# A change to a kernel

A Trainium2 kernel in raw Bass. Each change is traced through the code before it is run; then its result is given, and at the end why.

## The inputs

From the reference program:

~~~python
D_MODEL = 1024
BATCH = 1
SEQ = 256
DEPTH = 1
POOL_WIDTH = D_MODEL // 2
POOL_WINDOWS = (2, 4, 8, 16)
N_POOL_GROUPS = 4
POOL_GROUP = POOL_WIDTH // N_POOL_GROUPS
HEAD_DIM = 64
N_Q_HEADS = (D_MODEL // 2) // HEAD_DIM
N_KV_HEADS = N_Q_HEADS // 4
Q_PER_KV = N_Q_HEADS // N_KV_HEADS
ATTN_WIDTH = N_Q_HEADS * HEAD_DIM
KV_WIDTH = N_KV_HEADS * HEAD_DIM
WINDOW = 128
BLOCK = 128
N_BUCKETS = 32
MAX_DISTANCE = 128
N_EXPERTS = 32
TOP_K = 4
D_FF = D_MODEL
SWIGLU_LIMIT = 7.0
SWIGLU_ALPHA = 1.702
RMS_EPS = 1e-5
IN_WIDTH = POOL_WIDTH + ATTN_WIDTH + 2 * KV_WIDTH + 2 * D_MODEL
SPLITS = (POOL_WIDTH,
          POOL_WIDTH + ATTN_WIDTH,
          POOL_WIDTH + ATTN_WIDTH + KV_WIDTH,
          POOL_WIDTH + ATTN_WIDTH + 2 * KV_WIDTH,
          POOL_WIDTH + ATTN_WIDTH + 2 * KV_WIDTH + D_MODEL)
kernel_name = "hybrid_pool_swa_sink_moe"
_drawn_inputs = setup_inputs
def setup_inputs(seed: int = 0) -> dict:
    key = jax.random.key(seed)
    ks = jax.random.split(key, 20)
    f32 = jnp.float32
    n = lambda k, shape, s: jax.random.normal(k, shape, f32) * s
    return {
        "x": n(ks[0], (BATCH, SEQ, D_MODEL), 1.0),
        "norm1_g": 1.0 + n(ks[1], (DEPTH, D_MODEL), 0.02),
        "w_in": n(ks[2], (DEPTH, D_MODEL, IN_WIDTH), D_MODEL ** -0.5),
        "pool_w": n(ks[3], (DEPTH, N_POOL_GROUPS, POOL_GROUP, POOL_GROUP), POOL_GROUP ** -0.5),
        "pool_scale": 1.0 + n(ks[4], (DEPTH, POOL_WIDTH), 0.02),
        "w_pool_proj": n(ks[5], (DEPTH, POOL_WIDTH, D_MODEL), POOL_WIDTH ** -0.5),
        "sinks": n(ks[6], (DEPTH, N_Q_HEADS), 1.0),
        "w_attn_proj": n(ks[7], (DEPTH, ATTN_WIDTH, D_MODEL), ATTN_WIDTH ** -0.5),
        "w_out": n(ks[8], (DEPTH, D_MODEL, D_MODEL), D_MODEL ** -0.5),
        "norm2_g": 1.0 + n(ks[9], (DEPTH, D_MODEL), 0.02),
        "w_router": n(ks[10], (DEPTH, D_MODEL, N_EXPERTS), D_MODEL ** -0.5),
        "b_router": n(ks[11], (DEPTH, N_EXPERTS), 0.01),
        "w_up": n(ks[12], (DEPTH, N_EXPERTS, D_MODEL, 2 * D_FF), D_MODEL ** -0.5),
        "b_up": n(ks[13], (DEPTH, N_EXPERTS, 2 * D_FF), 0.01),
        "w_down": n(ks[14], (DEPTH, N_EXPERTS, D_FF, D_MODEL), D_FF ** -0.5),
        "b_down": n(ks[15], (DEPTH, N_EXPERTS, D_MODEL), 0.01),
        "rel_bias": n(ks[16], (N_BUCKETS, N_Q_HEADS), 0.5),
        "final_g": 1.0 + n(ks[17], (D_MODEL,), 0.02),
    }
def setup_inputs(seed=0):
    import zlib
    import numpy as np
    out = dict(_drawn_inputs(seed))
    spreads = {}
    factors = {'sinks': 2.829, 'b_up': 8.0, 'b_down': 8.0, 'final_g': 2.871}
    for name, (base, spread) in spreads.items():
        noise = np.random.default_rng([zlib.crc32(name.encode()), seed]).standard_normal(out[name].shape)
        drawn = base * np.exp(spread * noise) if base else spread * noise
        out[name] = __import__('jax').numpy.asarray(drawn.astype(out[name].dtype))
    for name, factor in factors.items():
        out[name] = (out[name] * factor).astype(out[name].dtype)
    return out
~~~

## The kernel

This version passes the check below. Parts that the changes do not touch are left out, as marked.

~~~python
import math
from contextlib import ExitStack
import numpy as np
import concourse.bass as bass
from concourse import mybir
F32 = mybir.dt.float32
I32 = mybir.dt.int32
ALU = mybir.AluOpType
ACT = mybir.ActivationFunctionType
AX = mybir.AxisListType
P = 128
D = 1024
SEQ = 256
TT = SEQ // P
KD = D // P
POOL_WIDTH = 512
POOL_WINDOWS = (2, 4, 8, 16)
NG = len(POOL_WINDOWS)
PAD = max(POOL_WINDOWS)
HEADS, KV_HEADS, HD = 8, 2, 64
ATTN_WIDTH = HEADS * HD
KW = ATTN_WIDTH // P
WINDOW = 128
N_BUCKETS, MAX_DISTANCE = 32, 128
MASKED = -1e30
E, TOP_K = 32, 4
LIMIT, ALPHA, EPS = 7.0, 1.702, 1e-5
SLOTS = P // 2
PASSES = E // 2
ROUNDS = SEQ // SLOTS - 1
LISTED = 16
NJ, CH = 4, 512
CF = CH // 2
UNRANKED = 1024.0
NEVER = -3.0e38
R = 10
SLOT = KD * CH
LANDED = 16
BIAS_PASS = 2
C_U, C_KV, C_Q, C_GP, W_POOL, C_GPA, W_ATTN, C_GA, C_GA2, W_OUT0, W_OUT1 = range(11)
MIXER_LOADS = 11
W_IN_LOAD = [C_U, C_Q, C_KV, C_GP, C_GPA, C_GA, C_GA2]
GATE_POOL_AT = POOL_WIDTH + ATTN_WIDTH + 2 * KV_HEADS * HD
GATE_ATTN_AT = GATE_POOL_AT + D
KK, MH = 4, 2
UP_LOADS = 2 * KK
LOADS = UP_LOADS + 2 * MH
EXPERTS_AT = MIXER_LOADS
ALL_LOADS = EXPERTS_AT + PASSES * LOADS - 1
FIRST, LAST = 0, PASSES - 1
# ... lines 51 to 53 left out
def position(g, i):
    if g < LAST - 1:
        return g * LOADS + i - ((g, i) > ASIDE)
    begin, later = (LAST - 1) * LOADS - 1, g - (LAST - 1)
# ... lines 58 to 71 left out
def count_landed():
    loads = [len(range(slot, MIXER_LOADS, R)) for slot in range(R)]
    at = {}
    for g, i in ORDER:
        slot = (EXPERTS_AT + position(g, i)) % R
        if (g, i) in IN_PARTS:
            continue
        if in_pairs(g) and i % 2:
            at[g, i] = at[g, i - 1]
        else:
            loads[slot] += 1
# ... lines 83 to 97 stand in the diff
UNIT = {name: n for n, (name, _) in enumerate(UNITS)}
def t5_bucket(dist):
    max_exact = N_BUCKETS // 2
    d = np.maximum(dist, 1).astype(np.float32)
# ... lines 102 to 105 left out
def bucket_map():
    dist = 2 * WINDOW - 1 - np.arange(3 * WINDOW)
    inside = (dist >= 0) & (dist < WINDOW)
    rows = np.zeros((N_BUCKETS + 1, 3 * WINDOW), np.float32)
    rows[t5_bucket(np.clip(dist, 0, None))[inside], np.flatnonzero(inside)] = 1.0
    rows[N_BUCKETS, ~inside] = MASKED
    return rows
def hybrid_block_kernel(nc, x, norm1_g, w_in, pool_w, pool_scale, w_pool_proj, sinks, w_attn_proj,
# ... lines 114 to 119 left out
    with ExitStack() as ctx:
        def sb(name, shape, dt=F32):
            return ctx.enter_context(nc.sbuf_tensor(name, shape, dt))
        def sem(name):
            return ctx.enter_context(nc.semaphore(name))
        ring = sb("ring", [P, R, SLOT])
        bank = [ctx.enter_context(nc.psum_tensor(f"bank{i}", [P, CH], F32)) for i in range(8)]
        acc = sb("acc", [P, TT, D])
        h_buf = sb("h_buf", [P, 2 * D])
        hT = h_buf[:, :].rearrange("p (k t) -> p k t", k=KD)
# ... lines 130 to 136 left out
        mixedT = m_buf[:, :].rearrange("p (k t) -> p k t", k=KD)
# ... lines 138 to 140 left out
        pooledT = u_buf[:, 0:NG * SEQ].rearrange("p (g t) -> p g t", g=NG)
# ... lines 142 to 149 left out
        attnT = z_buf[:, :].rearrange("p (k t) -> p k t", k=KW)
# ... lines 151 to 153 left out
        swi = sb("swi", [P, 3 * CF])
# ... lines 155 to 166 left out
        ones, before = row_buf[:, 0:P], row_buf[:, P:2 * P]
        rows = row_buf[:, 0:P].rearrange("p (e s) -> p e s", e=2)
# ... lines 169 to 187 left out
        gate = sb("gate", [P, TT, E])
# ... lines 189 to 198 left out
        parts = y[:, 0:SEQ]
        g1_rows = y[0:KD, CH:CH + P]
        scores1 = ring[:, 7, 0:2048].rearrange("p (h k) -> p h k", h=HEADS)
        scores0 = ring[:, 7, 2048:3072].rearrange("p (h k) -> p h k", h=HEADS)
        band = ring[:, 8, 0:2048].rearrange("p (h k) -> p h k", h=HEADS)
        xT = ring[:, 8, 2048:4096].rearrange("p (k t) -> p k t", k=KD)
        qT = ring[:, 7, 3072:4096].rearrange("p (k t) -> p k t", k=KW)
        kT = ring[:, 9, 3072:3584].rearrange("p (k t) -> p k t", k=KV_HEADS)
        vv = ring[:, 9, 3584:3840].rearrange("p (t d) -> p t d", t=TT)
# ... lines 208 to 213 stand in the diff
        full = [sem(f"slot{i}_full") for i in range(R)]
        x_loaded = [sem("x0_loaded"), sem("x1_loaded")]
        g2_loaded, g1_turned, g1_ready, w_u_begun = sem("g2_loaded"), sem("g1_turned"), sem("g1_ready"), sem("w_u_begun")
# ... lines 217 to 229 left out
        unit_done = sem("unit_done")
# ... lines 231 to 238 left out
        w_rt_ready, deal_ready = sem("w_rt_ready"), sem("deal_ready")
        x1T_ready, x1sq_ready, x1sq_added = sem("x1T_ready"), sem("x1sq_ready"), sem("x1sq_added")
        summed = sem("summed")
# ... lines 242 to 247 stand in the diff
        up_done, cols_done = sem("up_done"), sem("cols_done")
        glu_ready, lin_ready = sem("glu_ready"), sem("lin_ready")
        sigmoid_ready, gated_ready = sem("sigmoid_ready"), sem("gated_ready")
# ... lines 251 to 270 left out
        def emptied_at(name):
            if name == "rstd_rows":
                return hT_ready, KD
            if name.startswith("outT"):
                return x1T_ready, int(name[4:]) + 5
            if name == "squares":
                return std_ready, 2 * TT
            n = UNIT[name]
            by = UNITS[n][1]
            return emptied[by], sum(b == by for _, b in UNITS[:n + 1])
        def load_at(n):
            return full[n % R], LANDED * (n // R + 1)
        up_banks, down_banks, turn_bank, gather_bank = bank[0:4], bank[4:6], bank[6], bank[7]
        last_banks = bank[6:8]
        def scatter_bank(q):
# ... lines 286 to 291 stand in the diff
        @block.sync
        def _(sp):
            def load_w_in(n, c):
                wide = min(CH, w_in_d.shape[1] - c * CH)
                sp.dma_start(ring[:, n % R, 0:KD * wide].rearrange("p (k n) -> p k n", k=KD),
                             w_in_d[:, c * CH:c * CH + wide].rearrange("(k p) n -> p k n", p=P)).then_inc(full[n % R], LANDED)
            def load_rows(n, src):
                sp.dma_start(ring[:, n % R, :].rearrange("p (k n) -> p k n", n=D),
                             src.rearrange("(k p) n -> p k n", p=P)).then_inc(full[n % R], LANDED)
            def load_expert(slot, load, pair):
                dst = ring[:, slot, :]
                if load < UP_LOADS:
                    kk, e = load // 2, load % 2
                    src = w_up_d[bass.ds(pair * 2 + e, 1)].rearrange("e (p k) n -> p (e k n)", p=P)
                    sp.dma_start(dst, src[:, kk * SLOT:(kk + 1) * SLOT]).then_inc(full[slot], LANDED)
                else:
                    m, e = (load - UP_LOADS) // 2, load % 2
                    src = w_down_d[bass.ds(pair * 2 + e, 1), m * CH:(m + 1) * CH, :].rearrange("e (p k) n -> p (e k n)", p=P)
                    sp.dma_start(dst, src).then_inc(full[slot], LANDED)
            def load_two(g, i):
                slot, e = slot_of(g, i), (i // 2) % 2
# ... lines 313 to 317 left out
                sp.dma_start(ring[:, slot:slot + 2, :].rearrange("p s n -> p (s n)"), src).then_inc(full[slot], LANDED)
            def load_half(slot, g, load, h, landed):
                part = slice(h * SLOT // 2, (h + 1) * SLOT // 2)
# ... lines 321 to 328 left out
            def load_tail():
                src = w_down_d[2 * LAST:2 * LAST + 2, CH:2 * CH, :].rearrange("e (p k) n -> p e k n", p=P)
                pieces = [(slice(0, 2), slice(0, D)), (slice(2, 3), slice(0, D)), (slice(3, 4), slice(0, CH)), (slice(3, 4), slice(CH, D))]
                for (ks, cols), landed in zip(pieces, tail_landed):
                    for e in range(2):
                        dst = ring[:, slot_of(LAST, LOADS - 2 + e), :].rearrange("p (k n) -> p k n", n=D)
                        sp.dma_start(dst[:, ks, cols], src[:, e, ks, cols]).then_inc(landed, 16)
            for t in range(TT):
                sp.dma_start(acc[:, t, :], x_d[t]).then_inc(x_loaded[t], 16)
            w_u = w_in_d[:, 0:CH].rearrange("(h k p) n -> h p k n", h=2, p=P)
            for h, landed in enumerate((w_u_begun, full[C_U])):
                sp.dma_start(ring[:, C_U, h * SLOT // 2:(h + 1) * SLOT // 2].rearrange("p (k n) -> p k n", n=CH), w_u[h]).then_inc(landed, 16)
# ... lines 341 to 345 left out
            sp.wait_ge(unit_done, UNIT["pool1"] + 1)
            for j in range(NJ):
                sp.dma_start(bup[j * E:(j + 1) * E, :], b_up[0][:, j * CH:(j + 1) * CH]).then_inc(bup_loaded, 16)
            def load_aside(h):
# ... lines 350 to 352 left out
                sp.dma_start(aside[h], src[:, h * SLOT // 2:(h + 1) * SLOT // 2]).then_inc(aside_landed[h], 16)
            sp.wait_ge(std_ready, TT)
            load_aside(0)
            sp.wait_ge(unit_done, UNIT["attn1"] + 1)
# ... lines 357 to 365 stand in the diff
                if back >= UP_LOADS:
                    sp.wait_ge(down_done, MH * g + m + 1)
                elif kk == KK - 1:
# ... lines 369 to 377 stand in the diff
                    sp.wait_ge(w_out0_done, 1)
                load_expert(slot, load, FIRST)
            sp.wait_ge(unit_done, UNIT["back3"] + 1)
            load_aside(1)
            for g in range(LAST - 1):
# ... lines 383 to 393 left out
                if g == FIRST:
                    for h in range(2):
                        sp.wait_ge((rows_freed, up_done)[h], 1)
                        load_half(slot_of(g, LOADS - 1), g, LOADS - 1, h, early_landed[h])
                        load_half(slot_of(g + 1, 0), g + 1, 0, h, second_landed[h])
                    for h in range(2):
                        sp.wait_ge((rows2_freed, up_done)[h], 1 + h)
                        load_half(slot_of(g + 1, 1), g + 1, 1, h, second_landed[h])
                        load_half(slot_of(g + 1, 2), g + 1, 2, h, third_landed[h])
                    for h in range(2):
                        sp.wait_ge((rows3_freed, up_done)[h], 1 + 2 * h)
# ... lines 405 to 408 left out
                    rows = ((g + 1, 6, (down_done, 1), up3_landed), (g + 1, UP_LOADS, (down_done, MH), down0_landed),
# ... lines 410 to 450 left out
        def _(pool):
# ... lines 452 to 466 left out
            pool.wait_ge(*emptied_at("bias_rows"))
# ... lines 468 to 472 left out
            for step in range(NG):
                if step == 0:
                    pool.wait_ge(*emptied_at("u1"))
                else:
                    pool.wait_ge(summed, step)
                dst, far = sums[step % 2], 1 << step
# ... lines 479 to 484 stand in the diff
                pool.wait_ge(cols_done, NJ)
                nc.gpsimd.tensor_scalar(acc[:, t, :].rearrange("p (q k) -> p k q", k=KD), x1r[:, t, :].rearrange("p (k q) -> p k q", k=KD),
                                        std[:, t:t + 1], None, ALU.mult).then_inc(x1_ready, 1)
# ... lines 488 to 490 left out
            def scale_by_g(t):
                pool.wait_ge(added, (extras + PASSES - 1) * 4 + (t - 3))
                nc.gpsimd.tensor_tensor(result[:, t, 0:CH], acc[:, t, 0:CH], fin_g[:, 0:CH], ALU.mult).then_inc(scaled_ready, 1)
            scale_by_g(0)
            pool.wait_ge(ss_ready, TT)
            nc.gpsimd.tensor_scalar(late_bias, ss_half[:, :, 0], 1.0 / D, EPS, ALU.mult, ALU.add).then_inc(late_ready, 1)
# ... lines 497 to 499 left out
            nc.gpsimd.tensor_scalar(result[:, 0, 0:CH], result[:, 0, 0:CH], rstd[:, 0:1], None, ALU.mult).then_inc(first0_ready, 1)
        @block.scalar
        def _(act):
# ... lines 503 to 506 left out
            def link(ins):
                steps[0] += 1
                ins.then_inc(act_step, 1)
                act.wait_ge(act_step, steps[0])
            act.wait_ge(consts, 3)
            link(nc.scalar.activation(warm, eps, ACT.Sqrt))
            for t in range(TT):
                act.wait_ge(x_loaded[t], 16)
                link(nc.scalar.activation(squares[:, t, :], acc[:, t, :], ACT.Square, accum_out=ss[:, t:t + 1]))
                nc.scalar.activation(std[:, t:t + 1], ss[:, t:t + 1], ACT.Sqrt, bias=eps,
                                     scale=1.0 / D).then_inc(std_ready, 1)
            for m in range(4):
                act.wait_ge(unit_done, UNIT[f"xT{m}"] + 1)
                nc.scalar.copy(xT[:, 2 * m:2 * m + 2, :].rearrange("p k t -> p (k t)"), bank[UNIT[f"xT{m}"] % 8][:, :]).then_inc(emptied["act"], 1)
# ... lines 521 to 527 left out
            for i in range(2):
                act.wait_ge(unit_done, UNIT[f"q{i}"] + 1)
# ... lines 530 to 533 left out
            for i in range(2):
                act.wait_ge(unit_done, UNIT[f"pool{i}"] + 1)
                for g in (2 * i, 2 * i + 1):
                    ins = nc.scalar.activation(pooledT[:, g, :], bank[UNIT[f"pool{i}"] % 8][:, (g % 2) * SEQ:(g % 2 + 1) * SEQ],
                                               ACT.Copy, scale=psc[:, g:g + 1])
                ins.then_inc(emptied["act"], 1)
            act.wait_ge(negmax_ready, 1)
            for b, s in enumerate((scores0, scores1)):
                for h in range(HEADS):
# ... lines 543 to 567 stand in the diff
                act.wait_ge(x1T_ready, c + 1)
                if c >= 3:
                    act.wait_ge(x1sq_added, c - 2)
                nc.scalar.activation(sq_sum if c == 0 else x1sq[c % 2], x1T[:, c, :].rearrange("p (t s) -> p t s", t=TT),
                                     ACT.Square).then_inc(x1sq_ready, 1)
            act.wait_ge(unit_done, UNIT["squares"] + 1)
            nc.scalar.activation(std[:, 0:TT], bank[UNIT["squares"] % 8][:, 0:TT], ACT.Sqrt, bias=eps,
                                 scale=1.0 / D).then_inc(std_ready, TT)
            act.wait_ge(rstd_ready, 2 * TT)
            for j in range(4):
                t, half = j % 2, j // 2
                act.wait_ge(unit_done, UNIT[f"back{j}"] + 1)
# ... lines 580 to 583 left out
            for j in range(NJ):
                act.dma_start(bdn[j * E:(j + 1) * E, :], b_down[0][:, j * CF:(j + 1) * CF]).then_inc(bdn_loaded, 16)
# ... lines 586 to 588 left out
            def copy_spreadT(g, last=False):
                act.wait_ge(spreadT_done, g + 1)
                nc.scalar.copy(spreadT_of(last), down_banks[0][:, 0:SEQ]).then_inc(spreadT_copied, 1)
# ... lines 592 to 643 left out
        def _(pe):
            def begin(name):
                n = UNIT[name]
                if n >= 8:
                    pe.wait_ge(*emptied_at(UNITS[n - 8][0]))
                return bank[n % 8]
# ... lines 650 to 674 left out
            def chunk(n, wide=CH):
                return ring[:, n % R, 0:KD * wide].rearrange("p (k n) -> p k n", k=KD)
            def project(dst, w, c, rhs, kn):
                for k in range(kn):
                    ins = nc.tensor.matmul(dst, w[:, k, c * P:(c + 1) * P], rhs[:, k, :], start=(k == 0), stop=(k == kn - 1))
                return ins
# ... lines 681 to 700 left out
            ins.then_inc(unit_done, 1)
            pe.wait_ge(*load_at(C_Q))
            for i in range(2):
# ... lines 704 to 706 left out
                ins.then_inc(unit_done, 1)
            pe.wait_ge(pw_loaded, 16)
            pe.wait_ge(z_ready, 1)
            for i in range(2):
# ... lines 711 to 713 left out
                ins.then_inc(unit_done, 1)
            pe.wait_ge(*emptied_at("q1"))
            pe.wait_ge(*emptied_at("kv"))
            for blk, keys, groups in ((1, 2 * WINDOW, ((0, 1, 2, 3), (4, 5, 6, 7))), (0, WINDOW, (tuple(range(8)),))):
                for n, hs in enumerate(groups):
                    bs = [begin(f"scores{blk}_{2 * n + odd}") for odd in range(2)]
                    for at, h in enumerate(hs):
                        lo = HD * (h % 2)
                        ins = nc.tensor.matmul(bs[h % 2][:, (at // 2) * keys:(at // 2 + 1) * keys],
                                               qT[lo:lo + HD, h // 2, blk * P:(blk + 1) * P],
# ... lines 724 to 742 stand in the diff
                    pe.wait_ge(probs_ready, 1)
                for n in range(4):
                    if i < 4:
                        src = scores1[:, 2 * i + n // 2, (n % 2) * P:(n % 2 + 1) * P]
                    else:
# ... lines 748 to 754 stand in the diff
                    pe.wait_ge(*emptied_at("probsT4"))
                    pe.wait_ge(*emptied_at("probsT5"))
                for hp in (2 * i, 2 * i + 1):
                    at = (hp % 2) * SEQ
                    for blk, kt in ((0, 0), (1, 0), (1, 1)):
                        for h in (2 * hp, 2 * hp + 1):
                            lo = HD * (h % 2)
                            rhs = probsT1[:, h, kt, :] if blk else probsT0[:, h, :]
                            ins = nc.tensor.matmul(b[lo:lo + HD, at + blk * P:at + (blk + 1) * P],
# ... lines 764 to 770 stand in the diff
                return nc.tensor.matmul(outs[c % 4][:, (c // 4) * SEQ:(c // 4 + 1) * SEQ], w[:, k % 4, c * P:(c + 1) * P], mixedT[:, k, :],
                                        start=(k == 0 and c < 4), stop=(k == KD - 1), skip_group_check=True)
            pe.wait_ge(*load_at(W_OUT0))
            for k in range(4):
                pe.wait_ge(mixed_ready, k + 1)
# ... lines 776 to 778 left out
            square_bank, logit_bank = begin("squares"), begin("logits")
# ... lines 780 to 802 left out
            def turn_back(j, ks):
                t, half = j % 2, j // 2
# ... lines 805 to 868 left out
            def turn_hid(g, m, pairs, apart=False):
# ... lines 870 to 872 left out
                for c in range(4):
                    part = hid[:, 4 * m + c::KD] if pairs else hid[:, m * CH + c:(m + 1) * CH:4]
# ... lines 875 to 1074 left out
            def main_load(g):
                def slot_load(load):
                    place, row = (up_place, load // 2) if load < UP_LOADS else (down_place, (load - UP_LOADS) // 2)
                    i = place(g, row, load % 2)
                    slot, loads = LANDED_AT[g, i]
# ... lines 1080 to 1089 left out
            with pe.If(extras > 0):
                with pe.Fori(0, extras) as t:
                    def slot_load(load):
                        slot = extra_slots[load]
# ... lines 1094 to 1105 left out
        def _(dve):
            steps = [0]
            def link(ins):
                steps[0] += 1
                ins.then_inc(dve_step, 1)
                dve.wait_ge(dve_step, steps[0])
            def unit(name):
                dve.wait_ge(unit_done, UNIT[name] + 1)
                return bank[UNIT[name] % 8]
            def empties(ins):
                ins.then_inc(emptied["dve"], 1)
            def invert_std(t, first):
                dve.wait_ge(std_ready, first + t + 1)
                nc.vector.reciprocal(rstd[:, t:t + 1], std[:, t:t + 1]).then_inc(rstd_ready, 1)
            dve.wait_ge(g1_turned, 1)
            nc.vector.tensor_copy(g1, bank[UNIT["u0"]][:, 0:KD]).then_inc(g1_ready, 1)
            dve.wait_ge(consts, 4)
            for t in range(TT):
                invert_std(t, 0)
                dve.wait_ge(rstd_ready, t + 1)
                nc.vector.tensor_scalar(diag[:, t, :], ident[:, :], rstd[:, t:t + 1], None, ALU.mult).then_inc(diag_ready, 1)
            dve.wait_ge(g1_ready, 1)
            b = unit("rstd_rows")
            for k in range(KD):
                dve.wait_ge(*emptied_at(f"xT{k // 2}"))
# ... lines 1131 to 1136 left out
            link(nc.vector.tensor_copy(ids0[:, :], ids_i))
            for g, w in enumerate(POOL_WINDOWS):
                ins = nc.vector.tensor_scalar(inv_cnt[:, g, :], ids0[:, 0:PAD], 1.0, float(w), ALU.add, ALU.min)
            link(ins)
            link(nc.vector.reciprocal(inv_cnt[:, :, :], inv_cnt[:, :, :]))
            link(nc.vector.tensor_scalar(ids0[:, :], ids0[:, :], -UNRANKED, None, ALU.add))
            link(nc.vector.tensor_copy(ids[:, :], ids0[:, :]))
            dve.wait_ge(consts, 7)
# ... lines 1145 to 1150 stand in the diff
                    nc.vector.tensor_copy(kT[half * HD:(half + 1) * HD, kv, :], b[kv * HD:(kv + 1) * HD, 0:SEQ])
            empties(nc.vector.tensor_copy(vv.rearrange("p t d -> p (t d)"), b[:, SEQ:2 * SEQ]))
            dve.wait_ge(summed, NG)
            dve.wait_ge(*emptied_at("u1"))
            for g, w in enumerate(POOL_WINDOWS):
                nc.vector.scalar_tensor_tensor(zT[:, g, :], sums[g % 2][:, g, PAD:], 1.0 / w, uT[:, g, PAD:], ALU.mult, ALU.subtract)
                ins = nc.vector.tensor_tensor(head[:, g, :], sums[g % 2][:, g, PAD:2 * PAD], inv_cnt[:, g, :], ALU.mult)
            link(ins)
            nc.vector.tensor_tensor(zT[:, :, 0:PAD], head[:, :, :], uT[:, :, PAD:2 * PAD], ALU.subtract).then_inc(z_ready, 1)
            dve.wait_ge(band_loaded, 16)
            for n in range(4):
                b = unit(f"scores1_{n}")
                h0 = 4 * (n // 2) + n % 2
                empties(nc.vector.tensor_tensor(scores1[:, h0:h0 + 3:2, :], b[:, :].rearrange("p (h k) -> p h k", h=2),
                                                band[:, h0:h0 + 3:2, :], ALU.add))
            for n in range(2):
# ... lines 1167 to 1213 stand in the diff
            nc.vector.tensor_tensor(w_rt, w_rt, g2.unsqueeze(2).broadcast_to([P, KD, E]), ALU.mult).then_inc(w_rt_ready, 1)
            nc.vector.tensor_copy(deal.rearrange("p (k q) -> p k q", k=KD), ident[:, :].rearrange("p (q k) -> p k q", k=KD)).then_inc(deal_ready, 1)
            dve.wait_ge(xT_moved, 2)
            for c in range(KD):
                b = bank[UNIT[f"outT{c % 4}"] % 8]
                if c < 4:
                    dve.wait_ge(first_done, c + 1)
                else:
                    dve.wait_ge(unit_done, UNIT[f"outT{c - 4}"] + 1)
                nc.vector.tensor_tensor(x1T[:, c, :], x1T[:, c, :], b[:, (c // 4) * SEQ:(c // 4 + 1) * SEQ], ALU.add).then_inc(x1T_ready, 1)
                if 1 <= c < KD - 1:
# ... lines 1225 to 1227 left out
                    nc.vector.tensor_tensor(sq_sum, sq_sum, x1sq[c % 2], ALU.add).then_inc(x1sq_added, 1)
                if c == 6:
                    dve.wait_ge(parts_done, 1)
                    nc.vector.tensor_copy(parts, bank[UNIT["logits"] % 8][:, 0:SEQ]).then_inc(parts_copied, 1)
# ... lines 1232 to 1239 left out
            dve.wait_ge(*emptied_at("logits"))
# ... lines 1241 to 1273 left out
            def add(q, b):
# ... lines 1275 to 1288 left out
            def copy_y1(g, banks=down_banks):
                dve.wait_ge(down_done, g * MH + MH)
                for i in range(2):
                    part = slice(i * CF, (i + 1) * CF)
# ... lines 1293 to 1344 left out
            both = served[:, :].rearrange("p (g e) -> p g e", e=2)
            link(nc.vector.tensor_tensor(fuller, both[:, :, 0], both[:, :, 1], ALU.max))
            for r in range(ROUNDS):
                part = slice(r * PASSES, (r + 1) * PASSES)
# ... lines 1349 to 1405 left out
~~~

## The check

Each version is built for the chip and then run in the instruction-level simulator with its race detector on. The run must end, and the outputs must be finite and agree with the reference within bounds. A version can fail by a data race, a semaphore race, a deadlock, NaN or inf, wrong values, a read of memory that it has not written, or a refusal by the build. The simulator fills memory that was never written with NaN and refuses most reads of bytes that still belong to an earlier tile. The race detector takes semaphore waits and drains, with what follows from them, as order. Queue order serves between TensorE's matmuls and transposes, except in the row-tile case below; on another engine it does not order a compute instruction's write after an earlier compute instruction's read, whatever the distance. It also counts as data races, when nothing orders them, two engines on one PSUM bank and 32-partition quadrant, reads included; two matmuls from different row tiles of one tiling mode into one bank and quadrant; and two Pool instructions in which different Q7 cores both read or both write the same 16 partitions, the cores being counted from each operand's start partition. A wait on an engine's compute instruction covers its earlier compute instructions. Most reads of SBUF or PSUM bytes last written under another tensor's name are refused, padding included.

## Change 1, to the kernel above

~~~diff
--- before.py
+++ after.py
@@ -83,15 +83,18 @@
             at[g, i] = slot, loads[slot]
     return at, loads
 LANDED_AT, LANDED_LOADS = count_landed()
+PAIRS = 2 * (KD // 2)
+LAST_POOL = KD // 2 - 1
+PRODUCTS = 4
 UNITS = ([(f"xT{m}", "act") for m in range(4)]
          + [("rstd_rows", "hT"), ("bias_rows", "dve")]
          + [("u0", "dve"), ("u1", "dve"), ("kv", "dve"), ("q0", "act"), ("q1", "act")]
          + [("pool0", "act"), ("pool1", "act")]
          + [(f"scores1_{i}", "dve") for i in range(4)] + [(f"scores0_{i}", "dve") for i in range(2)]
-         + [(f"gate_pool{c}", "dve") for c in range(KD - 1)]
+         + [(f"gate{j}{half}", "dve") for j in range(LAST_POOL) for half in "ab"]
          + [(f"probsT{i}", "act" if i % 2 else "dve") for i in range(6)]
-         + [(f"gate_pool{KD - 1}", "dve"), ("attn0", "dve"), ("attn1", "dve")]
-         + [(f"gate_attn{c}", "dve") for c in range(KD)]
+         + [(f"gate{LAST_POOL}{half}", "dve") for half in "ab"] + [("attn0", "dve"), ("attn1", "dve")]
+         + [(f"gate{j}{half}", "dve") for j in range(LAST_POOL + 1, PAIRS) for half in "ab"]
          + [(f"outT{i}", "x1T") for i in range(4)] + [("squares", "std"), ("logits", "dve")]
          + [(f"back{j}", "act") for j in range(4)]
          + [("ranks", "dve"), ("served", "dve")])
@@ -208,6 +211,9 @@
         probsT1 = ring[:, 9, 0:2048].rearrange("p (h k q) -> p h k q", h=HEADS, k=2)
         probsT0 = ring[:, 9, 2048:3072].rearrange("p (h q) -> p h q", h=HEADS)
         sums = [ring[:, 9, n * 1088:(n + 1) * 1088].rearrange("p (g t) -> p g t", g=NG) for n in range(2)]
+        hT_sums = ring[:, C_U % R, 0:2048].rearrange("p (i k t) -> p i k t", i=4, k=KD // 2)
+        w_sums = ring[:, C_Q % R, 0:2048].rearrange("p (i k n) -> p i k n", i=4, k=KD // 2)
+        pre = [ring[:, C_Q % R, 2048 + n * CH:2048 + (n + 1) * CH] for n in range(2)]
         result = x1r
         fin_slot = ALL_LOADS % R
         fin_g = ring[:, fin_slot, 0:D]
@@ -242,6 +248,8 @@
         z_ready, negmax_ready = sem("z_ready"), sem("negmax_ready")
         exp_ready, probs_ready = sem("exp_ready"), sem("probs_ready")
         sig_ready, mixed_ready = sem("sig_ready"), sem("mixed_ready")
+        hT_sums_ready, w_sum_ready, product_done = sem("hT_sums_ready"), sem("w_sum_ready"), sem("product_done")
+        sum_read, pre_ready = sem("sum_read"), sem("pre_ready")
         centred, expd_ready = sem("centred"), sem("expd_ready")
         chosen_ready, gates_ready = sem("chosen_ready"), sem("gates_ready")
         extra_ready = sem("extra_ready")
@@ -286,6 +294,14 @@
             return bank[(6, 4, 5, 7)[q]]
         def spreadT_of(last):
             return gateT if last else spreadT
+        def gate_weights(j):
+            at = (GATE_POOL_AT if j <= LAST_POOL else GATE_ATTN_AT) + 2 * (j % (LAST_POOL + 1)) * P
+            n = W_IN_LOAD[at // CH]
+            wide = CH if n != C_GA2 else CH // 2
+            w = ring[:, n % R, 0:KD * wide].rearrange("p (k n) -> p k n", k=KD)
+            low, high = slice(0, KD // 2), slice(KD // 2, KD)
+            first, second = (slice(at % CH + c * P, at % CH + (c + 1) * P) for c in range(2))
+            return n, (w[:, low, first], w[:, high, first], w[:, low, second], w[:, high, second])
         def slot_of(g, i):
             return (EXPERTS_AT + position(g, i)) % R
         block = ctx.enter_context(nc.Block())
@@ -357,9 +373,9 @@
             load_w_in(C_GA, W_IN_LOAD.index(C_GA))
             load_w_in(C_GA2, W_IN_LOAD.index(C_GA2))
             load_rows(W_OUT0, w_out[0][0:CH, :])
-            load_rows(W_OUT1, w_out[0][CH:D, :])
-            last_use = ["outT3", "gate_pool1", "q1", "gate_pool5", "gate_pool7", "gate_attn1", "gate_attn7", "gate_attn5",
-                        "gate_attn7", "gate_attn7"]
+            last_gate = f"gate{PAIRS - 1}b"
+            last_use = ["outT3", "gate0b", last_gate, f"gate{LAST_POOL - 1}b", f"gate{LAST_POOL}b", f"gate{LAST_POOL + 1}b",
+                        last_gate, f"gate{PAIRS - 2}b", last_gate, last_gate]
             def wait_freed(g, load):
                 g, back = ORDER[position(g, load) - R]
                 m, kk = down_row(g, back), up_row(g, back)
@@ -369,9 +385,13 @@
                     sp.wait_ge(cols_done, NJ * (g + 1))
                 else:
                     sp.wait_ge(up_done, (KK - 1) * g + kk + 1)
-            for load in (1, 2, 3, 0, 4, 6, 5, 8, 9, 10):
+            for load in (2, 3, 0, 4, 6, 5, 1, 8, 9, 10):
                 slot = slot_of(FIRST, load)
                 sp.wait_ge(unit_done, UNIT[last_use[slot]] + 1)
+                if load == 5:
+                    load_rows(W_OUT1, w_out[0][CH:D, :])
+                if slot == C_Q:
+                    sp.wait_ge(mixed_ready, KD)
                 if slot == 8:
                     sp.wait_ge(xT_moved, 2)
                 if slot == W_OUT0:
@@ -479,6 +499,26 @@
                 nc.gpsimd.tensor_tensor(dst[:, step:NG, PAD:], src[:, step:NG, PAD:],
                                         src[:, step:NG, PAD - far:PAD + SEQ - far], ALU.add).then_inc(summed, 1)
                 src = dst
+            for j in range(PAIRS):
+                n, (a11, a12, a21, a22) = gate_weights(j)
+                s1, s2, s3, s4 = (w_sums[:, i] for i in range(4))
+                if j == 0:
+                    pool.wait_ge(unit_done, UNIT["q1"] + 1)
+                pool.wait_ge(*load_at(n))
+                if j >= 1:
+                    pool.wait_ge(product_done, PRODUCTS * (j - 1) + 2)
+                nc.gpsimd.tensor_tensor(s1, a21, a22, ALU.add).then_inc(w_sum_ready, 1)
+                pool.wait_ge(w_sum_ready, 4 * j + 1)
+                if j >= 1:
+                    pool.wait_ge(product_done, PRODUCTS * (j - 1) + 3)
+                nc.gpsimd.tensor_tensor(s2, s1, a11, ALU.subtract).then_inc(w_sum_ready, 1)
+                pool.wait_ge(w_sum_ready, 4 * j + 2)
+                if j >= 1:
+                    pool.wait_ge(product_done, PRODUCTS * (j - 1) + 4)
+                nc.gpsimd.tensor_tensor(s3, a11, a21, ALU.subtract).then_inc(w_sum_ready, 1)
+                if j >= 1:
+                    pool.wait_ge(unit_done, UNIT[f"gate{j - 1}b"] + 1)
+                nc.gpsimd.tensor_tensor(s4, a12, s2, ALU.subtract).then_inc(w_sum_ready, 1)
             for t in range(TT):
                 pool.wait_ge(begun_copied, 1)
                 pool.wait_ge(*emptied_at("back3"))
@@ -543,25 +583,20 @@
                     nc.scalar.activation(s[:, h, :], s[:, h, :], ACT.Exp, bias=stat[:, 1, b, h:h + 1],
                                          accum_out=stat[:, 3, b, h:h + 1])
             nc.scalar.activation(stat[:, 2], stat[:, 2], ACT.Exp).then_inc(exp_ready, 1)
-            gates = [f"gate_pool{c}" for c in range(KD)] + [f"gate_attn{c}" for c in range(KD)]
-            def gate_sigmoid(n):
-                u = UNIT[gates[n]]
-                act.wait_ge(unit_done, u + 1)
-                if n >= 2:
-                    act.wait_ge(*emptied_at(gates[n - 2]))
-                nc.scalar.activation(swi[:, (n % 2) * CF:(n % 2 + 1) * CF], bank[u % 8][:, 0:SEQ],
-                                     ACT.Sigmoid).then_inc(sig_ready, 1)
-            for c in range(KD - 1):
-                gate_sigmoid(c)
+            def gate_sigmoid(j):
+                act.wait_ge(pre_ready, j + 1)
+                nc.scalar.activation(pre[j % 2], pre[j % 2], ACT.Sigmoid).then_inc(sig_ready, 1)
+            for j in range(LAST_POOL):
+                gate_sigmoid(j)
             for i in range(1, 6, 2):
                 u = UNIT[f"probsT{i}"]
                 act.wait_ge(unit_done, u + 1)
                 dst = probsT1[:, 2 * i:2 * i + 2] if i < 4 else probsT0[:, 4 * (i - 4):4 * (i - 4) + 4]
                 dst = dst.rearrange("p h k q -> p (h k q)") if i < 4 else dst.rearrange("p h q -> p (h q)")
                 nc.scalar.copy(dst, bank[u % 8][:, :]).then_inc(emptied["act"], 1)
-            for c in range(KD - 1, 2 * KD):
-                gate_sigmoid(c)
-            act.wait_ge(unit_done, UNIT[f"gate_attn{KD - 1}"] + 1)
+            for j in range(LAST_POOL, PAIRS):
+                gate_sigmoid(j)
+            act.wait_ge(unit_done, UNIT[f"gate{PAIRS - 1}b"] + 1)
             nc.scalar.copy(x1T[:, KD // 2:KD, :], xT[:, KD // 2:KD, :]).then_inc(xT_moved, 1)
             link(nc.scalar.activation(warm, eps, ACT.Sqrt))
             for c in range(KD):
@@ -724,19 +759,48 @@
                                                kT[lo:lo + HD, h // 4, 0:keys], start=True, stop=True)
                         if at >= len(hs) - 2:
                             ins.then_inc(unit_done, 1)
-            def gated(kind, at, w_load, rhs, channels, rhs_ready):
-                for c in channels:
-                    n = W_IN_LOAD[(at + c * P) // CH]
-                    pe.wait_ge(*load_at(n))
-                    wide = CH if n != C_GA2 else CH // 2
-                    b = begin(f"{kind}{c}")
-                    project(b[:, 0:SEQ], chunk(n, wide), (at + c * P) % CH // P, hT, KD)
+            def gate_pair(j):
+                w_load, rhs, rhs_ready = (W_POOL, pooledT, "pool1") if j <= LAST_POOL else (W_ATTN, attnT, "attn1")
+                w_proj = ring[:, w_load % R, :].rearrange("p (k n) -> p k n", n=D)
+                n, (a11, a12, a21, a22) = gate_weights(j)
+                s1, s2, s3, s4 = (w_sums[:, i] for i in range(4))
+                t1, t2, t3, t4 = (hT_sums[:, i] for i in range(4))
+                b11, b21, b22 = hT[:, 0:KD // 2, 0:P], hT[:, KD // 2:KD, 0:P], hT[:, KD // 2:KD, P:SEQ]
+                a, b = begin(f"gate{j}a"), begin(f"gate{j}b")
+                x, y_, z, v = a[:, 0:P], a[:, P:2 * P], b[:, 0:P], b[:, P:2 * P]
+                def product(dst, w, rows, opens, closes=True):
+                    for k in range(KD // 2):
+                        ins = nc.tensor.matmul(dst, w[:, k, :], rows[:, k, :], start=(opens and k == 0), stop=(closes and k == KD // 2 - 1),
+                                               skip_group_check=True)
+                    return ins
+                def project_other(dst, c):
                     if c == 0:
                         pe.wait_ge(*load_at(w_load))
                         pe.wait_ge(*emptied_at(rhs_ready))
-                    w = ring[:, w_load % R, :].rearrange("p (k n) -> p k n", n=D)
-                    project(b[:, SEQ:2 * SEQ], w, c, rhs, KW).then_inc(unit_done, 1)
-            gated("gate_pool", GATE_POOL_AT, W_POOL, pooledT, range(KD - 1), "pool1")
+                    for k in range(KW):
+                        ins = nc.tensor.matmul(dst, w_proj[:, k, c * P:(c + 1) * P], rhs[:, k, :], start=False, stop=(k == KW - 1),
+                                               skip_group_check=True)
+                    return ins
+                c = 2 * (j % (LAST_POOL + 1))
+                pe.wait_ge(*load_at(n))
+                product(x, a11, b11, opens=True, closes=False).then_inc(product_done, 1)
+                pe.wait_ge(hT_sums_ready, 4)
+                pe.wait_ge(w_sum_ready, 4 * j + 1)
+                product(z, s1, t1, opens=True).then_inc(product_done, 1)
+                product(v, a22, t4, opens=False)
+                pe.wait_ge(sum_read, 2 * j + 1)
+                product(x, a12, b21, opens=False)
+                project_other(a[:, SEQ:2 * SEQ], c)
+                pe.wait_ge(w_sum_ready, 4 * j + 2)
+                product(y_, s2, t2, opens=False, closes=False).then_inc(product_done, 1)
+                project_other(b[:, SEQ:2 * SEQ], c + 1)
+                pe.wait_ge(sum_read, 2 * j + 2)
+                pe.wait_ge(w_sum_ready, 4 * j + 3)
+                product(y_, s3, t3, opens=False).then_inc(product_done, 1)
+                pe.wait_ge(w_sum_ready, 4 * j + 4)
+                product(x, s4, b22, opens=True).then_inc(unit_done, 2)
+            for j in range(LAST_POOL):
+                gate_pair(j)
             for i in range(6):
                 b = begin(f"probsT{i}")
                 if i == 0:
@@ -748,7 +812,7 @@
                         src = scores0[:, 4 * (i - 4) + n, :]
                     ins = nc.tensor.transpose(b[:, n * P:(n + 1) * P], src, ident[:, :])
                 ins.then_inc(unit_done, 1)
-            gated("gate_pool", GATE_POOL_AT, W_POOL, pooledT, [KD - 1], "pool1")
+            gate_pair(LAST_POOL)
             for i in range(2):
                 b = begin(f"attn{i}")
                 if i == 0:
@@ -764,7 +828,8 @@
                                                    vv[:, kt, HD * (h // 4):HD * (h // 4 + 1)], rhs,
                                                    start=(kt == 0), stop=(blk == kt))
                 ins.then_inc(unit_done, 1)
-            gated("gate_attn", GATE_ATTN_AT, W_ATTN, attnT, range(KD), "attn1")
+            for j in range(LAST_POOL + 1, PAIRS):
+                gate_pair(j)
             outs = [begin(f"outT{i}") for i in range(4)]
             def out_part(c, k):
                 w = ring[:, (W_OUT0 + k // 4) % R, :].rearrange("p (k n) -> p k n", n=D)
@@ -1145,6 +1210,14 @@
             for i in range(2):
                 b = unit(f"u{i}")
                 empties(nc.vector.tensor_copy(uT[:, 2 * i:2 * i + 2, PAD:], b[:, :].rearrange("p (g t) -> p g t", g=2)))
+            h_low, h_high = hT[:, 0:KD // 2, :], hT[:, KD // 2:KD, :]
+            t1, t2, t3, t4 = (hT_sums[:, i] for i in range(4))
+            nc.vector.tensor_tensor(t1, h_low[:, :, P:SEQ], h_low[:, :, 0:P], ALU.subtract).then_inc(hT_sums_ready, 1)
+            nc.vector.tensor_tensor(t3, h_high[:, :, P:SEQ], h_low[:, :, P:SEQ], ALU.subtract).then_inc(hT_sums_ready, 1)
+            dve.wait_ge(hT_sums_ready, 1)
+            nc.vector.tensor_tensor(t2, h_high[:, :, P:SEQ], t1, ALU.subtract).then_inc(hT_sums_ready, 1)
+            dve.wait_ge(hT_sums_ready, 3)
+            nc.vector.tensor_tensor(t4, t2, h_high[:, :, 0:P], ALU.subtract).then_inc(hT_sums_ready, 1)
             b = unit("kv")
             for kv in range(KV_HEADS):
                 for half in range(2):
@@ -1167,47 +1240,94 @@
                 b = unit(f"scores0_{n}")
                 empties(nc.vector.tensor_tensor(scores0[:, n:HEADS:2, :], b[:, :].rearrange("p (h k) -> p h k", h=4),
                                                 band[:, n:HEADS:2, WINDOW:], ALU.add))
+            def regions(j):
+                a, b = bank[UNIT[f"gate{j}a"] % 8], bank[UNIT[f"gate{j}b"] % 8]
+                return a[:, 0:P], a[:, P:2 * P], b[:, 0:P], b[:, P:2 * P]
+            def read_first(j):
+                x, y_, z, v = regions(j)
+                dve.wait_ge(product_done, PRODUCTS * j + 1)
+                if j >= 2:
+                    dve.wait_ge(*emptied_at(f"gate{j - 2}b"))
+                nc.vector.tensor_copy(pre[j % 2][:, 2 * P:3 * P], x).then_inc(sum_read, 1)
+            def read_second(j):
+                x, y_, z, v = regions(j)
+                p = pre[j % 2]
+                dve.wait_ge(product_done, PRODUCTS * j + 3)
+                dve.wait_ge(sum_read, 2 * j + 1)
+                nc.vector.tensor_copy(p[:, 0:P], x)
+                nc.vector.tensor_tensor(p[:, P:2 * P], p[:, 2 * P:3 * P], y_, ALU.add).then_inc(sum_read, 1)
+            def read_third(j):
+                x, y_, z, v = regions(j)
+                p = pre[j % 2]
+                dve.wait_ge(unit_done, UNIT[f"gate{j}b"] + 1)
+                dve.wait_ge(sum_read, 2 * j + 2)
+                nc.vector.tensor_tensor(p[:, 3 * P:4 * P], p[:, 2 * P:3 * P], y_, ALU.add)
+                link(nc.vector.tensor_tensor(p[:, P:2 * P], p[:, P:2 * P], z, ALU.add))
+                nc.vector.tensor_tensor(p[:, 2 * P:3 * P], p[:, 3 * P:4 * P], v, ALU.subtract)
+                nc.vector.tensor_tensor(p[:, P:2 * P], p[:, P:2 * P], x, ALU.add)
+                nc.vector.tensor_tensor(p[:, 3 * P:4 * P], p[:, 3 * P:4 * P], z, ALU.add).then_inc(pre_ready, 1)
+            def mix(j):
+                c = 2 * (j % (LAST_POOL + 1))
+                p = pre[j % 2]
+                dve.wait_ge(sig_ready, j + 1)
+                for half in range(2):
+                    b = unit(f"gate{j}{'ab'[half]}")
+                    part = p[:, half * SEQ:(half + 1) * SEQ]
+                    if j <= LAST_POOL:
+                        empties(nc.vector.tensor_tensor(mixedT[:, c + half, :], part, b[:, SEQ:2 * SEQ], ALU.mult))
+                    else:
+                        empties(nc.vector.tensor_tensor(part, part, b[:, SEQ:2 * SEQ], ALU.mult))
+                if j > LAST_POOL:
+                    dve.wait_ge(*emptied_at(f"gate{j}b"))
+                    both = mixedT[:, c:c + 2, :].rearrange("p k t -> p (k t)")
+                    nc.vector.tensor_tensor(both, both, p, ALU.add).then_inc(mixed_ready, 2)
             dve.wait_ge(sinks_loaded, 16)
             dve.wait_ge(*emptied_at("scores0_1"))
+            read_first(0)
             nc.vector.tensor_reduce(stat[:, 0, 0, :], scores0, AX.X, ALU.max)
             link(nc.vector.tensor_reduce(stat[:, 0, 1, :], scores1, AX.X, ALU.max))
             sink2 = snk.unsqueeze(1).broadcast_to([P, 2, HEADS])
             link(nc.vector.tensor_tensor(stat[:, 0], stat[:, 0], sink2, ALU.max))
             nc.vector.tensor_tensor(stat[:, 2], sink2, stat[:, 0], ALU.subtract)
             nc.vector.tensor_scalar(stat[:, 1], stat[:, 0], -1.0, None, ALU.mult).then_inc(negmax_ready, 1)
+            read_second(0)
+            read_third(0)
+            read_first(1)
             dve.wait_ge(exp_ready, 1)
             link(nc.vector.tensor_tensor(stat[:, 3], stat[:, 3], stat[:, 2], ALU.add))
             link(nc.vector.reciprocal(stat[:, 4], stat[:, 3]))
             nc.vector.tensor_tensor(scores0, scores0, stat[:, 4, 0, :].unsqueeze(2).broadcast_to([P, HEADS, WINDOW]), ALU.mult)
+            read_second(1)
             nc.vector.tensor_tensor(scores1, scores1, stat[:, 4, 1, :].unsqueeze(2).broadcast_to([P, HEADS, 2 * WINDOW]),
                                     ALU.mult).then_inc(probs_ready, 1)
-            def gated(kind, c, n):
-                b = unit(f"{kind}{c}")
-                dve.wait_ge(sig_ready, n + 1)
-                s = swi[:, (n % 2) * CF:(n % 2 + 1) * CF]
-                if kind == "gate_pool":
-                    empties(nc.vector.tensor_tensor(mixedT[:, c, :], s, b[:, SEQ:2 * SEQ], ALU.mult))
-                else:
-                    if c >= 1:
-                        dve.wait_ge(mixed_ready, c)
-                    empties(nc.vector.tensor_tensor(swi[:, 2 * CF:3 * CF], s, b[:, SEQ:2 * SEQ], ALU.mult))
-                    dve.wait_ge(*emptied_at(f"{kind}{c}"))
-                    nc.vector.tensor_tensor(mixedT[:, c, :], mixedT[:, c, :], swi[:, 2 * CF:3 * CF], ALU.add).then_inc(mixed_ready, 1)
-            for c in range(KD - 1):
-                gated("gate_pool", c, c)
+            mix(0)
+            read_third(1)
+            read_first(2)
+            mix(1)
+            read_second(2)
+            read_third(2)
+            mix(2)
             for i in range(0, 6, 2):
                 b = unit(f"probsT{i}")
                 dst = probsT1[:, 2 * i:2 * i + 2] if i < 4 else probsT0[:, 4 * (i - 4):4 * (i - 4) + 4]
                 dst = dst.rearrange("p h k q -> p (h k q)") if i < 4 else dst.rearrange("p h q -> p (h q)")
                 empties(nc.vector.tensor_copy(dst, b[:, :]))
-            gated("gate_pool", KD - 1, KD - 1)
+            read_first(LAST_POOL)
+            read_second(LAST_POOL)
+            read_third(LAST_POOL)
+            mix(LAST_POOL)
             for i in range(2):
                 b = unit(f"attn{i}")
                 empties(nc.vector.tensor_copy(attnT[:, 2 * i:2 * i + 2, :].rearrange("p k (b q) -> p (k b) q", q=P),
                                               b[:, :].rearrange("p (b q) -> p b q", q=P)[:, :, ::-1]))
-            for c in range(KD):
-                gated("gate_attn", c, KD + c)
-            dve.wait_ge(unit_done, UNIT[f"gate_attn{KD - 1}"] + 1)
+            for j in range(LAST_POOL + 1, PAIRS):
+                read_first(j)
+                if j > LAST_POOL + 1:
+                    mix(j - 1)
+                read_second(j)
+                read_third(j)
+            mix(PAIRS - 1)
+            dve.wait_ge(unit_done, UNIT[f"gate{PAIRS - 1}b"] + 1)
             nc.vector.tensor_copy(x1T[:, 0:KD // 2, :], xT[:, 0:KD // 2, :]).then_inc(xT_moved, 1)
             dve.wait_ge(router_loaded, 32)
             dve.wait_ge(g2_loaded, 16)
~~~

### Trace

1. Hunks in order.
- Constants `PAIRS` = 8, `LAST_POOL` = 3, `PRODUCTS` = 4; `UNITS` gets `gate{j}a/b`.
- New ring views: `hT_sums` (slot 0), `w_sums` and `pre` (slot 2).
- Semaphores `hT_sums_ready`, `w_sum_ready`, `product_done`, `sum_read`, `pre_ready`.
- `gate_weights(j)`: four [128,4,128] quarters a11, a12, a21, a22.
- SP: W_OUT1 load moved, new `last_use`, new load order, `mixed_ready` wait.
- Pool: s1..s4 per pair.
- ACT: sigmoid in place on `pre`.
- PE: `gate_pair`, seven products into regions x, y_, z, v of two banks.
- DVE: t1..t4, `read_first/second/third`, `mix`.

2. Unit numbers. xT 0-3, rstd_rows 4, bias_rows 5, u 6-7, kv 8, q 9-10, pool 11-12, scores1 13-16, scores0 17-18, gate0a..gate2b 19-24, probsT 25-30, gate3a/b 31-32, attn 33-34, gate4a..7b 35-42, outT 43-46. Before: 7+6+1+2+8 = 24 units between 19 and 42; now 6+6+2+2+8 = 24, so later numbers are unchanged. Banks of gate0: 3 and 4; gate1: 5, 6; gate2: 7, 0; gate3: 7, 0; gate4: 3, 4; gate7: 1, 2. `then_inc(unit_done, 2)` takes the count from 19 to 21 = `UNIT["gate0b"] + 1`.

3. Indices. GATE_POOL_AT = 1280, GATE_ATTN_AT = 2304. j=0: at 1280, chunk 2, C_KV, columns 256..511. j=1: 1536, C_GP, 0. j=3: 2048, C_GPA, 0. j=4: 2304, C_GPA, 256. j=5: 2560, C_GA (slot 7). j=7: 3072, C_GA2, `wide` 256, columns 0..255. All in range. `w_sums` is 4×4×128 = 2048 floats, `pre` 2048..3071 of a 4096 slot.

4. Algebra. With a11·b11 = P1, s1·t1 = z, a22·t4 = v, s2·t2 = y first, s3·t3 added later. t1 = b12−b11, t3 = b22−b12, t2 = b22−t1, t4 = t2−b21: Winograd's form. p[0] = P1+a12·b21 = C11. p[1] = P1+P6+P5+P3 = C12. p[3] first = P1+P6+P7 = U3; p[2] = U3−P4 = C21; p[3] = U3+P5 = C22. Layout matches `mix`: half 0 is channel c over 256 tokens.

5. Written-bits. The Trainium skill, PSUM — Partial Sum Buffer, states that a start matmul clears the bits of the whole bank, and later non-start matmuls overwrite where clear and add where set. Bank a: x opens (clears), a12·b21 adds, `project_other` and y_ overwrite at k=0 and then add, s3·t3 adds onto y_. The final `product(x, s4, b22, opens=True)` clears bits when every other group in a is finished; data stay. Bank b: z opens, v and the projection overwrite. Values come out right.

6. PSUM bank sharing, bank a. `read_first` reads x after `product_done` 4j+1; PE's next writes (z, v) go to b; the next write to a follows `pe.wait_ge(sum_read, 2 * j + 1)`. `read_second` reads x and y_ after 4j+3; meanwhile PE writes `b[:, SEQ:2 * SEQ]`, and returns to a only after `sum_read` 2j+2. `read_third` and `mix` follow `unit_done`. ACT no longer reads these banks. Reuse: `begin("gate4a")` waits on emptying of unit 27; `begin("gate3a")` on gate2a, emptied in `mix(2)`, after `read_third(2)`. The `empties` order on DVE matches the unit order. No collision.

7. Who frees slot 0 for `hT_sums`? DVE has just passed `unit("u1")`, so PE's reads of C_U are complete. t2 waits count 1 (t1), t4 waits 3 (t2); PE waits 4. SP refills slot 0 after `outT3`. Slot 2: Pool waits `UNIT["q1"] + 1` before s1; `pre` writes come after later `unit_done` waits. Ordered.

8. Pool loop. s1 of j overwrites after product 4(j−1)+2 (z), s2 after +3 (y_), s3 after +4, s4 after gate(j−1)b. Pool's own earlier reads: s2(j−1) read s1; `w_sum_ready` 4(j−1)+2 was awaited. s4(j−1) read s2; is it done before s2(j) writes? `pool.wait_ge(w_sum_ready, 4 * j + 1)` is s1(j), which covers earlier Pool instructions. All operands start at partition 0 in SBUF, legal for GpSimd.

9. SP. Slot of load i in pass 0 is (11+i)%10 below the aside: load 5 gives slot 6 or a shifted value; `ASIDE` is left out. At `load == 5` the wait precedes W_OUT1 into slot 0, whose last readers of `hT_sums` are gate7's products; for slot 6 the wait is `last_gate`, which covers them. Load 1 (slot 2) waits `mixed_ready` 8 = 4×2, covering the last read of `pre`. Weight slots read by Pool: PE's last product waited s4, which covers Pool's reads.

10. DVE neighbours in `read_third`. The Trainium skill, VectorE: DVE Perf Modes, warns that consecutive Vector instructions are not made safe against each other without a semaphore, and the check says queue order does not order a write after an earlier read on a non-TensorE engine. Instructions in order, for j=0:
- A writes p[384:512], reads p[256:384], y_.
- B (linked) writes p[128:256]; the link's wait covers A.
- C: `nc.vector.tensor_tensor(p[:, 2 * P:3 * P], p[:, 3 * P:4 * P], v, ALU.subtract)` reads p[384:512], writes p[256:384]. Its write after A's read is ordered by the link.
- D updates p[128:256] after B, linked.
- E: `nc.vector.tensor_tensor(p[:, 3 * P:4 * P], p[:, 3 * P:4 * P], z, ALU.add)` writes p[384:512].
Is E's write ordered after C's read of p[384:512]? Between C and E stands only D, with no `link`, no wait, no drain. C carries no increment. E overwrites the bytes C reads with nothing but queue order between them, "whatever the distance". This is a write-after-read race, present in the first call `read_third(0)` and in every later one.

11. Remaining `pre` accesses. `read_first(2)` writes `pre[0]` after `emptied_at("gate0b")`, the last read in `mix(0)`. For j=5, `mix(4)` ends with a read of p in the add to `mixedT`; `read_first(6)` rewrites `pre[0]` after waiting only gate4b's emptying, but `read_second(5)`/`read_third(5)` wait on later `sum_read` values of DVE, which cover it. ACT's sigmoid is gated by `pre_ready`, and `mix` by `sig_ready`. `read_second` waits `sum_read` 2j+1 before reading p[256:384].

12. Deadlock before step 10's point? `read_first(0)` needs gate0's first product; `begin` waits on pool0/pool1 emptied by ACT before `negmax_ready`, so it proceeds. `read_second(0)` needs Pool's s2, which follows `summed` and q1. `begin("gate1a")` waits scores1_0, already emptied. `begin("gate2a")` waits scores1_2. In the attention loop `begin("gate7a")` waits attn0. No cycle is formed. Every instruction has at most one PSUM input, as the Trainium skill's PSUM page requires of Vector.

13. Weighing. The arithmetic, written-bits and bank guards hold, and no cycle appears. The unordered overwrite of `p[:, 3 * P:4 * P]` after C's read in `read_third(0)` does not depend on schedule and is met at the first gate pair, ahead of anything resting on the omitted `ASIDE`. An objection to reading x in an open group is not shown by the printed lines. The version should fail by a data race on `pre`.

Verdict before the run: it fails with a data race (chance of passing: 7 in 100).

### Result

The version passed the check. It also gave the right result on a Trainium2 chip.

## Why change 1 passed

A near version failed with a data race:

~~~text
PsumBankConflict: PSUM bank conflict (core 0): DVE READ(bank3) and the earlier PE WRITE(bank3) both use PSUM bank 3, partitions 0-31, and nothing orders them: the earlier instruction is PE instruction #152 and engine DVE is only synchronized with PE instructions through #140.
Prior Instruction I-1378 :  PE Matmult out=[dt.float32@bank3_set+256:[[512, 128], [1, 256]]] in=[dt.float32@u_buf_set+768:[[1088, 128], [1, 256]], dt.float32@ring_set+19456:[[40960, 128], [1, 128]]] start_tensor_calc=False stop_tensor_calc=True tile_size=(128, 128) tile_position=(0, 0) 
[cut]
~~~

From that version to this one (the hunks that bear on the fault; 5 others are left out):

~~~diff
--- before.py
+++ after.py
@@ -768,5 +768,5 @@
                 b11, b21, b22 = hT[:, 0:KD // 2, 0:P], hT[:, KD // 2:KD, 0:P], hT[:, KD // 2:KD, P:SEQ]
                 a, b = begin(f"gate{j}a"), begin(f"gate{j}b")
-                x, v, y_, z = a[:, 0:P], a[:, P:2 * P], b[:, 0:P], b[:, P:2 * P]
+                x, y_, z, v = a[:, 0:P], a[:, P:2 * P], b[:, 0:P], b[:, P:2 * P]
                 def product(dst, w, rows, opens, closes=True):
                     for k in range(KD // 2):
@@ -789,7 +789,7 @@
                 product(z, s1, t1, opens=True).then_inc(product_done, 1)
                 product(v, a22, t4, opens=False)
-                project_other(a[:, SEQ:2 * SEQ], c)
                 pe.wait_ge(sum_read, 2 * j + 1)
                 product(x, a12, b21, opens=False)
+                project_other(a[:, SEQ:2 * SEQ], c)
                 pe.wait_ge(w_sum_ready, 4 * j + 2)
                 product(y_, s2, t2, opens=False, closes=False).then_inc(product_done, 1)
@@ -1245,5 +1245,5 @@
                 return a[:, 0:P], a[:, P:2 * P], b[:, 0:P], b[:, P:2 * P]
             def read_first(j):
-                x, v, y_, z = regions(j)
+                x, y_, z, v = regions(j)
                 dve.wait_ge(product_done, PRODUCTS * j + 1)
                 if j >= 2:
~~~

The most fragile place is the bank that PE and DVE share in `gate_pair`. The Trainium skill, PSUM — Partial Sum Buffer, says that two engines on one bank and quadrant collide even at disjoint columns.

`read_first` copies `x` out of bank a after only `product_done` 4j+1. PE must therefore stay out of that bank until `pe.wait_ge(sum_read, 2 * j + 1)`. Here the products issued before that wait, `z` and `v`, both lie in bank b, and `project_other(a[:, SEQ:2 * SEQ], c)` stands after it.

The near version had `v` in bank a and issued the projection before the wait. The message fits this:
- Bank 3 is `gate0a` (19 % 8).
- I-1378 writes 256 columns at +256.
- Its inputs are `u_buf`+768, which is `pooledT[:, 3]`, and ring+19456 = 4×4096+3×1024, which is W_POOL at k=3. This is the projection's last matmul.
- #140 to #152 is 12 instructions, matching z, v and the projection at four each.
- The message as cut does not print the reader. By that count #140 is the last matmul of the first `x` product, which is all that `read_first(0)` waits for, so the reader is its copy.

In `read_third`, the in-place add to `p[:, 3 * P:4 * P]` follows a read of those bytes with no wait, and the detector accepted it. The likely reason is that the add itself reads what it writes. No printed rule states this.

The trace in hindsight. Step 10 decided the forecast: "E overwrites the bytes C reads with nothing but queue order between them". The missing wait was read correctly, and the check's wording, taken literally, supports the step. The run disagrees with that wording for this pair.

The step assumed that an in-place update counts as a plain overwrite. The VectorE page it cited measures only same-engine read-after-write, and the `link` already covers that case here. The printed code gave a hint but no proof: the true overwrite of `p[:, 2 * P:3 * P]` stands behind the `link`, while E also reads its destination. Step 13 then ranked this as all but certain.

Step 11 needs a correction. The wait in `read_second(5)`, `sum_read` 11, is met by `read_first(5)`, which precedes `mix(4)`. The cover comes later: `read_third(5)`'s wait for 12 and its `link` follow that read.

Step 7 is wrong that SP refills slot 0 after `outT3`. The first refill is W_OUT1 (10 % 10 = 0) at `load == 5`, as step 9 says; `outT3` gates only the expert load after it.

Steps 2 to 6 recount correctly, and step 6 closed the real bank risk.

To carry over. When DVE reads one region of a PSUM bank in mid-sequence, list every matmul between the producer's increment and PE's wait on that read, and check that none lands in the same bank. An in-place DVE update after an earlier DVE read of the same bytes passed here without a wait, so such a pair is a doubt rather than a certain race.
